# A change to a kernel

A Trainium2 kernel in Tile. Each change is traced through the code before it is run; then its result is given, and at the end why.

## The inputs

From the reference program:

~~~python
D_MODEL = 1024
BATCH = 1
SEQ = 1024
DEPTH = 1
MEM_LEN = 256
N_MIXERS = 4
GROUP_WIDTH = D_MODEL // N_MIXERS
N_HEADS = 4
HEAD_DIM = GROUP_WIDTH // N_HEADS
GLA_KEY_DIM = HEAD_DIM // 2
GLA_LOWRANK = 16
GLA_GATE_NORM = 16.0
GDN_CONV = 4
CHUNK = 64
ROPE_BASE = 10000.0
XATTN_HEADS = 4
XATTN_HEAD_DIM = D_MODEL // XATTN_HEADS
D_FF = 2816
FFN_CONV = 3
EPS = 1e-6
IN_SPLITS = (
    GROUP_WIDTH, GROUP_WIDTH, GROUP_WIDTH, GROUP_WIDTH,
    GROUP_WIDTH, GROUP_WIDTH, GROUP_WIDTH, N_HEADS, N_HEADS, GROUP_WIDTH,
    N_HEADS * GLA_KEY_DIM, N_HEADS * GLA_KEY_DIM, GROUP_WIDTH, GLA_LOWRANK, GROUP_WIDTH,
    GROUP_WIDTH, GROUP_WIDTH, GROUP_WIDTH, GROUP_WIDTH,
)
IN_WIDTH = sum(IN_SPLITS)
kernel_name = 'hybrid_parallel_heads_decoder'
~~~

The reference program's inputs, by name, type and shape:

~~~text
x: float32 [1, 1024, 1024]
mem: float32 [1, 256, 1024]
positions: int32 [1, 1024]
mix_norm_w: float32 [1, 1024]
w_in: float32 [1, 1024, 3864]
gdn_conv_w: float32 [1, 4, 768]
gdn_a_log: float32 [1, 4]
gdn_dt_bias: float32 [1, 4]
gdn_norm_w: float32 [1, 64]
gla_gk_up: float32 [1, 16, 128]
gla_gk_bias: float32 [1, 128]
gla_norm_w: float32 [1, 64]
hgrn_lb_logits: float32 [1, 256]
hgrn_norm_w: float32 [1, 64]
w_out: float32 [1, 1024, 1024]
xattn_norm_w: float32 [1, 1024]
mem_norm_w: float32 [1024]
xattn_wq: float32 [1, 1024, 1024]
xattn_wk: float32 [1, 1024, 1024]
xattn_wv: float32 [1, 1024, 1024]
xattn_wo: float32 [1, 1024, 1024]
ffn_norm_w: float32 [1, 1024]
ffn_up: float32 [1, 1024, 5632]
ffn_conv_w: float32 [1, 3, 5632]
ffn_down: float32 [1, 2816, 1024]
final_norm_w: float32 [1024]
~~~

## The kernel

This version passes the check below. Parts that the changes do not touch are left out, as marked.

~~~python
import math
from contextlib import ExitStack
import numpy as np
import concourse.bass as bass
import concourse.tile as tile
from concourse import bass_utils, mybir
F32 = mybir.dt.float32
F32R = mybir.dt.float32r
I32 = mybir.dt.int32
AF = mybir.ActivationFunctionType
ALU = mybir.AluOpType
AX = mybir.AxisListType
PSUM = bass.MemoryType.PSUM
DRAM = bass.MemoryType.DRAM
P = 128
T = 1024
D = 1024
NK = 8
C = 64
NG = 4
GT = 256
HD = 64
EPS = 1e-6
DFF = 2816
MEM = 256
_COLS = {}
def _consts():
    parts = []
    at = 0
    def add(name, a):
        nonlocal at
        a = np.asarray(a, np.float32).reshape(P, -1)
        _COLS[name] = (at, at + a.shape[1])
        at += a.shape[1]
        parts.append(a)
# ... lines 36 to 49 left out
    dec = np.where(rel[:, None] >= 0, np.exp(lgn[:, :, None] * np.maximum(rel, 0)[:, None]), 0.0)
    add("dec", dec * HD ** -0.5)
    add("qdec", np.exp(lgt[:, :, None] * (c + 1.0)[None, None]))
    add("kdec", np.exp(lgn * (C - 1.0 - i64)[:, None]) * HD ** -0.5)
    add("cdec", np.exp(lgt * C))
    fr = (10000.0 ** (-np.arange(0, HD, 2) / HD)).astype(np.float32)
    add("freq", fr[i32])
    add("sgn", np.where(i64 < 32, -1.0, 1.0))
# ... lines 58 to 68 left out
    add("sel", np.tile(np.concatenate(sel, 1), (4, 1)))
# ... lines 70 to 72 left out
NCONST = _consts().shape[1]
class Kern:
    pass
def bc(ap, axis, n):
    u = ap.unsqueeze(axis)
    s = list(u.shape)
    s[axis] = n
    return u.to_broadcast(s)
def tt(e, out, a, b, op):
    e.tensor_tensor(out=out, in0=a, in1=b, op=op)
def setup(K, tc, ctx, consts):
    nc = K.nc = tc.nc
    K.tc = tc
    K.cp = ctx.enter_context(tc.tile_pool(name="cpool", bufs=1, reuse_waits="tile"))
    K.dp = ctx.enter_context(tc.tile_pool(name="dpool", bufs=1, space=DRAM))
    ct = K.cp.tile([P, NCONST], F32, name="consts")
    nc.sync.dma_start(out=ct, in_=consts)
    K.ct = ct
    K.c = lambda n: ct[:, _COLS[n][0]:_COLS[n][1]]
    K.eps = K.c("eps")
def mx(K, name):
    return K.px.tile([P, 512], F32, tag="mx", name=name)
def mm(K, out, l, r, start=True, stop=True):
    K.nc.tensor.matmul(out, lhsT=l, rhs=r, start=start, stop=stop)
def rsqrt(K, out, x, scale):
    K.nc.scalar.activation(out, x, AF.Ln, bias=K.eps, scale=scale)
    K.nc.scalar.activation(out, out, AF.Exp, scale=-0.5)
def rsqrt_few(K, y, t, x, scale):
    V = K.nc.vector
    V.tensor_scalar(x, x, scale, EPS, op0=ALU.mult, op1=ALU.add)
    V.tensor_scalar(y.bitcast(I32), x.bitcast(I32), 1, None, op0=ALU.logical_shift_right)
    V.tensor_scalar(y.bitcast(I32), y.bitcast(I32), -1, 0x5F3759DF, op0=ALU.mult, op1=ALU.add)
    for _ in range(3):
        tt(V, t, y, y, ALU.mult)
        V.scalar_tensor_tensor(t, t, -0.5, x, op0=ALU.mult, op1=ALU.mult)
        V.scalar_tensor_tensor(y, t, 1.5, y, op0=ALU.add, op1=ALU.mult)
HT = [slice(0, 64), slice(64, 128)]
HN = [slice(64, 128), slice(0, 64)]
class Thread:
    def __init__(self, K, name, psum, pool, bufs):
        self.K, self.name, self.psum, self.pool, self.bufs = K, name, psum, pool, bufs
    def mx(self, name):
        return self.psum.tile([P, 512], F32, tag="mx", name=name)
    def tile(self, shape, tag, name=None, dt=F32):
        return self.pool.tile(shape, dt, tag=self.name + tag, name=name or tag, bufs=self.bufs.get(tag, 1))
def pairs(t):
    return t.rearrange("p (a t) -> p a t", a=2)
def chunks(t):
    return t.rearrange("p (a n c) -> p a n c", a=2, c=C)
def flat(t):
    return t.rearrange("p a t -> p (a t)")
def units(t):
    return flat(t).rearrange("p (u c) -> p u c", c=C)
def unit(src, u):
    return src[:, u // 4, (u % 4) * C:(u % 4) * C + C]
def natural(th, src, name):
    ps = th.mx(name)
    for u in range(8):
        for h in range(2):
            mm(th.K, ps[HN[h], u * 64:u * 64 + 64], unit(src, u), th.K.c("id")[:, HT[h]])
    return ps
def group_load(th, src, g, tag):
    t = th.tile([P, 2, GT], tag)
    th.K.nc.sync.dma_start(out=t, in_=src.rearrange("a p t -> p a t")[:, :, g * GT:(g + 1) * GT])
    return t
def swap_load(th, src, g, tag):
    t = th.tile([P, 2, GT], tag)
    for b in range(4):
        th.K.nc.sync.dma_start(out=t[b * 32:b * 32 + 32],
                               in_=src[:, (b ^ 1) * 32:(b ^ 1) * 32 + 32, g * GT:(g + 1) * GT].rearrange("a p t -> p a t"))
    return t
def value_load(th, st, zv, g):
    for h in range(2):
        for p in range(2):
            c0 = (2 * p + h) * HD
            th.K.nc.sync.dma_start(
                out=st[h][HN[h], p * GT:p * GT + GT].rearrange("t (n x) -> t n x", x=HD),
                in_=zv[g * GT:(g + 1) * GT, c0:c0 + HD].rearrange("(n t) x -> t n x", t=C))
def out_norm(th, ops, o, g, gate=None):
    K = th.K
    V = K.nc.vector
    y = th.tile([P, 512], "on")
    K.nc.scalar.square(y, ops)
    s = th.tile([P, 3, 8], "ons")
    V.tensor_reduce(s[:, 0], y.rearrange("p (u x) -> p u x", x=HD), axis=AX.X, op=ALU.add)
    rsqrt_few(K, s[:, 1], s[:, 2], s[:, 0], 1.0 / HD)
    v = lambda t: t.rearrange("p (u x) -> p u x", x=HD)
    tt(V, v(y), v(ops), bc(s[:, 1], 2, HD), ALU.mult)
    if gate is not None:
        t = th.tile([P, 2, 256], "gt")
        K.nc.sync.dma_start(out=t, in_=gate[g * GT:(g + 1) * GT, :].rearrange("(i t) c -> t i c", t=P))
        tt(K.nc.gpsimd, y, y, flat(t), ALU.mult)
    K.nc.sync.dma_start(out=o[g * GT:(g + 1) * GT, :].rearrange("(i t) c -> t i c", t=P),
                        in_=y.rearrange("p (i c) -> p i c", i=2))
def mix_tiles(th):
    st = th.tile([P, 2, 512], "st")
    mv = th.tile([P, 2, 512], "mv")
    return [st[:, h] for h in range(2)], [mv[:, h] for h in range(2)]
def out_product(th, st, mv, o, g, order=range(8), gate=None):
    ops = th.mx("ops")
    for u in order:
        us = slice(u * 64, u * 64 + 64)
        p, n = u // 4, u % 4
        for h in range(2):
            c0 = n // 2 * 256 + (2 * p + h) * HD
            mm(th.K, ops[n % 2 * 64:n % 2 * 64 + 64, c0:c0 + HD], mv[h][:, us], st[h][:, us])
    out_norm(th, ops, o, g, gate)
def gdn_gates(K, G_, th, ab, alog, dtb):
    nc = K.nc
    V, S_ = nc.vector, nc.scalar
# ... lines 183 to 185 left out
    t = th.tile([64, 2, C], "ab")
    V.tensor_copy(t, pt[0:64, 0:P].rearrange("r (s c) -> r s c", c=C))
    ba, bb = t[0:32], t[32:64]
    hc = th.tile([4, 2], "hc")
# ... lines 190 to 192 left out
    al = th.tile([32, 2], "al")
# ... lines 194 to 196 left out
    x, e, d, s, gc = (th.tile([32, 2, C], n) for n in ("x", "e", "d", "s", "gc"))
    V.tensor_scalar(x, ba, al[:, 1:2], None, op0=ALU.add)
    S_.activation(e, x, AF.Abs)
    S_.activation(e, e, AF.Exp, scale=-1.0)
    V.tensor_scalar(d, e, 2.0, None, op0=ALU.add)
    V.reciprocal(d, d)
# ... lines 203 to 209 left out
    V.scalar_tensor_tensor(s, x, 0.0, s, op0=ALU.max, op1=ALU.add)
# ... lines 211 to 213 left out
    G_.dgc = K.dp.tile([2, 32, C], F32, name="dgc")
# ... lines 215 to 228 left out
def exp_ratio(K, R, first, second, mask):
    G = K.nc.gpsimd
    tt(G, R, first, second, ALU.subtract)
    R3 = R if len(R.shape) == 3 else R.rearrange("p a n c -> p (a n) c")
    tt(G, R3, R3, bc(K.c(mask), 1, 8), ALU.add)
    K.nc.scalar.activation(R, R, AF.Exp)
def gdn_conv(K, G_, th, n, p, convw, done):
    nc = K.nc
    V, S_, G = nc.vector, nc.scalar, nc.gpsimd
    i = "qkv".index(n) * 2 + p
    w = [convw[:, j * 6 + i:j * 6 + i + 1] for j in range(4)]
    z = th.tile([P, T + 3], "z")
    G.memset(z[:, 0:3], 0.0)
    def evac(hf, acc):
        o = hf * 512
        tt(V, z[:, o + 3:o + 515], acc, K.rbc[hf], ALU.mult)
        c_ = th.tile([P, 512], "c")
        S_.mul(c_, z[:, o + 3:o + 515], w[3])
        for j in (2, 1, 0):
            V.scalar_tensor_tensor(c_, z[:, o + j:o + j + 512], w[j], c_, op0=ALU.mult, op1=ALU.add)
        S_.activation(c_, c_, AF.Silu)
        if n != "v":
            sq = th.tile([P, 512], "sq")
            S_.square(sq, c_)
            ss = th.mx("ss")
            mm(K, ss, K.c("bd"), sq)
            rsqrt(K, sq, ss, 1.0)
            V.scalar_tensor_tensor(c_, c_, HD ** -0.5 if n == "q" else 1.0, sq, op0=ALU.mult, op1=ALU.mult)
        if n != "v":
            nc.sync.dma_start(out=done[n][p, :, o:o + 512], in_=c_)
        if n != "q":
            ps = th.mx("nat")
            for i in range(4):
                nc.tensor.transpose(ps[:, i * P:(i + 1) * P], c_[:, i * P:(i + 1) * P], K.c("id"))
            t = th.tile([P, 512], "cn")
            S_.copy(t, ps)
            nc.sync.dma_start(out=done["n" + n][o:o + 512, p * P:(p + 1) * P].rearrange("(i t) c -> t i c", t=P),
                              in_=t.rearrange("p (i c) -> p i c", c=P))
        if n == "k":
            u0 = p * 16 + hf * 8
            kk = th.mx("kk")
            for u in range(8):
                us = slice(u * 64, u * 64 + 64)
                for h in range(2):
                    mm(K, kk[HN[h], us], c_[HT[h], us], c_[HT[h], us])
            sp = th.tile([P, 8, C], "spr")
            for h in range(2):
                nc.sync.dma_start(out=sp[HN[h]], in_=G_.dgc[h:h + 1, u0:u0 + 8, :].to_broadcast([64, 8, C]))
            R = th.tile([P, 8, C], "R")
            exp_ratio(K, R, bc(G_.gcp[:, u0:u0 + 8], 2, C), sp, "r1m")
            tt(G, R, R, bc(G_.betp[:, u0:u0 + 8], 2, C), ALU.mult)
            A = th.pool.tile([P, 8, C], F32, tag=f"A{p}{hf}", name=f"A{p}{hf}")
            tt(V, A, kk.rearrange("p (u c) -> p u c", c=C), R, ALU.mult)
            G_.A[p * 2 + hf] = A
    return evac
def gdn_solve(K, G_, th):
    nc = K.nc
    V, G = nc.vector, nc.gpsimd
    A = G_.A
    da = K.dp.tile([2, 2, 32, 32, 32], F32, name="da")
    for q in range(4):
        for e in range(4):
            nc.sync.dma_start(out=da[q // 2, q % 2, e * 8:e * 8 + 8].rearrange("u i j -> i u j"),
                              in_=A[e][q * 32:q * 32 + 32, :, q % 2 * 32:q % 2 * 32 + 32])
    N = th.tile([P, 32, 32], "g4", "N")
    nc.sync.dma_start(out=N, in_=da.rearrange("h b u i j -> (h b u) i j"))
    TT = th.tile([P, 32, 32], "g4", "TT")
    G.memset(TT, 0.0)
    G.memset(TT.rearrange("p a b -> p (a b)")[:, 0:1024:33], 1.0)
    pr = th.tile([P, 32, 32], "g4", "pr")
    for i in range(1, 32):
        tt(V, pr[:, :i, :i], TT[:, :i, :i], bc(N[:, i, :i], 1, i), ALU.mult)
        V.tensor_reduce(TT[:, :i, i], pr[:, :i, :i], axis=AX.X, op=ALU.add, negate=True)
    Tn = th.tile([P, 32, 32], "g4", "Tn")
    G.tensor_copy(Tn, TT.rearrange("p c r -> p r c"))
    out = []
    for t, name in ((Tn, "dn"), (TT, "dt")):
        dd = K.dp.tile([2, 2, 32, 32, 32], F32, name=name)
        nc.sync.dma_start(out=dd.rearrange("h b u i j -> (h b u) i j"), in_=t)
        c_ = th.tile([P, 32, 32], "g4", "c" + name)
        for q in range(4):
            nc.sync.dma_start(out=c_[q * 32:q * 32 + 32], in_=dd[q // 2, q % 2].rearrange("u i j -> i u j"))
        out.append(c_)
    Dn, Dt = out
    tb = G_.tb
    for e in range(4):
        eu = slice(e * 8, e * 8 + 8)
        wps, zps = th.mx("wps"), th.mx("zps")
        W = th.tile([P, 8, 32], "W")
        for h in range(2):
            lo, hi = slice(h * 64, h * 64 + 32), slice(h * 64 + 32, h * 64 + 64)
            for u in range(8):
                mm(K, wps[lo, u * 32:u * 32 + 32], A[e][hi, u, 0:32], Dt[hi, e * 8 + u, :])
            V.tensor_copy(W[lo], wps[lo, 0:256].rearrange("p (u j) -> p u j", j=32))
            for u in range(8):
                mm(K, zps[lo, u * 32:u * 32 + 32], Dn[lo, e * 8 + u, :], W[lo, u, :])
            V.tensor_scalar(tb[lo, eu, 32:64], zps[lo, 0:256].rearrange("p (u j) -> p u j", j=32),
                            -1.0, None, op0=ALU.mult)
            G.tensor_copy(tb[lo, eu, 0:32], Dt[lo, eu, :])
            G.tensor_copy(tb[hi, eu, 32:64], Dt[hi, eu, :])
            G.memset(tb[hi, eu, 0:32], 0.0)
def gdn_scan(K, G_, th, done, o, gate):
    nc = K.nc
    V, S_, G = nc.vector, nc.scalar, nc.gpsimd
    us = lambda t, g: t.rearrange("p (a n) -> p a n", a=2)[:, :, g * 4:g * 4 + 4]
    us4 = lambda t, g: bc(us(t, g), 3, C)
    def spread(g, at):
        t = th.tile([P, 2, 4, C], "gsp")
        for h in range(2):
            row = G_.dgc[h:h + 1].rearrange("o (a n) c -> o a n c", a=2)[:, :, g * 4:g * 4 + 4, :]
            nc.sync.dma_start(out=t[at[h]], in_=row.to_broadcast([64, 2, 4, C]))
        return t
    stat = lambda: (lambda t: [t[:, h] for h in range(2)])(th.tile([P, 2, 512], "st"))
# ... lines 342 to 344 left out
    for g in range(NG):
        kg, qg = (group_load(th, done[n], g, "ld" + n) for n in "kq")
        kt, bv = (th.tile([P, 2, 4, C], n) for n in ("kt", "bv"))
# ... lines 348 to 350 left out
        cd = th.tile([P, 2, 4], "cd")
        S_.activation(cd, gct[:, :, :, C - 1], AF.Exp)
        ktf = th.tile([P, 2, 4], "ktf")
# ... lines 354 to 357 left out
        mv_ = th.tile([P, 2, 512], "mv")
# ... lines 359 to 363 left out
        for n in range(4):
# ... lines 365 to 369 left out
            X = th.tile([P, 2, C], "X")
# ... lines 371 to 381 left out
            if n == 1:
# ... lines 383 to 386 left out
                R = th.tile([P, 2, 4, C], "R")
                exp_ratio(K, R, gcn, us4(G_.gcp, g), "r2m")
                E = th.tile([P, 2, 4, C], "E")
# ... lines 390 to 396 left out
            Sd = th.tile([P, 2, C], "Sd")
# ... lines 398 to 409 left out
def state_and_output(th, g, kn, F, carry, st, mv, o, hist):
    K = th.K
# ... lines 412 to 418 left out
    for n in range(4):
# ... lines 420 to 422 left out
        for p in range(2):
            nc.vector.scalar_tensor_tensor(dst[:, p, m, :], hist[:, p, n, :], F(p, n), kv4[:, p, n, :],
                                           op0=ALU.mult, op1=ALU.add)
    for h in range(2):
# ... lines 427 to 430 left out
def rope_tables(K, positions, th):
    nc = K.nc
    V, S_ = nc.vector, nc.scalar
    pi = th.tile([P, T], "g4", "pos", dt=I32)
    nc.sync.dma_start(out=pi, in_=positions.to_broadcast([P, T]))
    pf = th.tile([P, T], "g4", "posf")
    V.tensor_copy(pf, pi)
    V.tensor_scalar(pf, pf, K.c("freq"), None, op0=ALU.mult)
    magic = 1.5 * 2 ** 23
    c1 = 6.28125
    c2 = float(np.float32(np.float32((2 * math.pi - c1) * 2 ** 21).astype(np.int64) / 2.0 ** 21))
    c3 = float(np.float32(2 * math.pi - c1 - c2))
    lim = float(np.float32(3.1415925))
    out = K.dp.tile([2, P, T], F32, name="rope")
    for i, (turn, add) in enumerate(((0.25, math.pi / 2), (0.0, 0.0))):
        n = th.tile([P, T], "g4", "n")
        r = th.tile([P, T], "g4", "r")
        V.tensor_scalar(n, pf, 1.0 / (2 * math.pi), turn, op0=ALU.mult, op1=ALU.add)
        V.tensor_scalar(n, n, magic, magic, op0=ALU.add, op1=ALU.subtract)
        V.scalar_tensor_tensor(r, n, -c1, pf, op0=ALU.mult, op1=ALU.add)
        V.scalar_tensor_tensor(r, n, -c2, r, op0=ALU.mult, op1=ALU.add)
        V.scalar_tensor_tensor(r, n, -c3, r, op0=ALU.mult, op1=ALU.add)
        if add:
            V.tensor_scalar(r, r, add, lim, op0=ALU.add, op1=ALU.min)
            V.tensor_scalar(r, r, -lim, None, op0=ALU.max)
            S_.activation(r, r, AF.Sin)
        else:
            V.tensor_scalar(r, r, -lim, lim, op0=ALU.max, op1=ALU.min)
            S_.activation(r, r, AF.Sin, scale=K.c("sgn"))
        nc.sync.dma_start(out=out[i], in_=r)
    return out
def retention(K, th, zq, zk, zv, rope, o):
    nc = K.nc
    V, S_, G = nc.vector, nc.scalar, nc.gpsimd
    hist = th.tile([P, 2, 4, C], "hist")
    G.memset(hist[:, :, 0, :], 0.0)
    qdec = pairs(K.c("qdec"))
    cdec = K.c("cdec")
    for g in range(NG):
        cs = th.tile([P, 2, GT], "l3")
        nc.sync.dma_start(out=cs, in_=rope.rearrange("a p t -> p a t")[:, :, g * GT:(g + 1) * GT])
        rot = []
        for z, tag, stag in ((zk, "l1", "tot"), (zq, "v", "ST")):
            x = group_load(th, z, g, tag)
            y = swap_load(th, z, g, stag)
            tt(V, x, x, bc(cs[:, 0], 1, 2), ALU.mult)
            tt(G, y, y, bc(cs[:, 1], 1, 2), ALU.mult)
            tt(V, x, x, y, ALU.add)
            rot.append(x)
        kg, qg = rot
        st, mv = mix_tiles(th)
        value_load(th, st, zv, g)
        yield
        sp = th.mx("sp")
        for u in range(8):
            for h in range(2):
                mm(K, sp[HN[h], u * 64:u * 64 + 64], unit(kg, u)[HT[h]], unit(qg, u)[HT[h]])
        dec = bc(pairs(K.c("dec")), 2, 4)
        for h in range(2):
            tt(V, chunks(mv[h])[HN[h]], chunks(sp)[HN[h]], dec[HN[h]], ALU.mult)
            tt(G, chunks(mv[h])[HT[h]], qg.rearrange("p a (n c) -> p a n c", c=C)[HT[h]],
               bc(qdec, 2, 4)[HT[h]], ALU.mult)
        yield
        kps = natural(th, kg, "kps")
        kn = th.tile([P, 512], "kn")
        for p in range(2):
            S_.mul(kn[:, p * GT:p * GT + GT], kps[:, p * GT:p * GT + GT], K.c("kdec")[:, p:p + 1])
        carry = th.tile([P, 2, 4, C], "hist") if g < NG - 1 else None
        yield
        yield from state_and_output(th, g, kn, lambda p, n: cdec[:, p:p + 1], carry, st, mv, o, hist)
        hist = carry
def blocks(t, m):
    return t.rearrange("p u (b s m) -> p u b s m", s=2, m=m)
LEVELS = (1, 2, 4, 8, 16, 32)
def level_mask(K, i, m):
    return K.c("lm")[:, i * 32:i * 32 + 32].bitcast(I32).rearrange("p (b m) -> p b m", m=m)
def totals(th, f, nu):
    tots = [f]
    t = th.tile([P, nu * C], "tot")
    at = 0
    n = nu * 32
    while n >= nu:
        prev = tots[-1].rearrange("p (b s) -> p b s", s=2)
        cur = t[:, at:at + n]
        tt(th.K.nc.gpsimd, cur, prev[:, :, 0], prev[:, :, 1], ALU.mult)
        tots.append(cur)
        at += n
        n //= 2
    return tots
def next_level(K, Qd, Kt, tot, m):
    Qb = Qd.rearrange("p h u (b s m) -> p h (u b) s m", s=2, m=m)[:, :, :, 1, :]
    Kb = Kt.rearrange("p u (b s m) -> p (u b) s m", s=2, m=m)[:, :, 0, :]
    tb = tot.rearrange("p (b s) -> p b s", s=2)
    tt(K.nc.vector, Qb, Qb, bc(bc(tb[:, :, 0], 2, m), 1, Qb.shape[1]), ALU.mult)
    tt(K.nc.gpsimd, Kb, Kb, bc(tb[:, :, 1], 2, m), ALU.mult)
def gated(K, th, nh, load_q, load_k, load_f, zv, o):
    nc = K.nc
    V, S_, G = nc.vector, nc.scalar, nc.gpsimd
# ... lines 529 to 535 left out
    hist = th.tile([P, na, 4, C], "hist")
    G.memset(hist[:, :, 0, :], 0.0)
    q_bufs = [th.tile([P, nh, nu, C], n) for n in ("st", "mv")]
# ... lines 539 to 541 left out
    for g in range(NG):
# ... lines 543 to 546 left out
        v = th.tile([P, 2, 256], "v")
        nc.sync.dma_start(out=v, in_=zv[g * GT:(g + 1) * GT, :].rearrange("(i t) c -> t i c", t=P))
        tot = totals(th, f, nu)
        ST = th.tile([P, 8, C], "ST")
# ... lines 551 to 577 left out
        kn = th.tile([P, na * 2, P], "kn")
        S_.copy(kn, kps[:, 0:na * 256].rearrange("p (b c) -> p b c", c=P))
        kv = [th.mx("kv") for _ in range(2)]
        for u, (a, n) in enumerate(where):
            for h in range(nh):
                x0 = (a * nh + h) * HD
                c0 = (a * 2 + n // 2) * HD
                mm(K, kv[n % 2][hr[h], c0:c0 + HD], kn[half[u], a * 2 + n // 2, hr[h]], v[half[u], n // 2, x0:x0 + HD])
        carry = th.tile([P, na, 4, C], "hist") if g < NG - 1 else None
        F = tot[6]
        for n in range(4):
# ... lines 589 to 591 left out
            for a in range(na):
                c0 = (a * 2 + n // 2) * HD
                u = a * 4 + n
                V.scalar_tensor_tensor(dst[:, a, m, :], hist[:, a, n, :], F[:, u:u + 1], kv[n % 2][:, c0:c0 + HD],
                                       op0=ALU.mult, op1=ALU.add)
        yield
        ops = th.mx("ops")
        for u, (a, n) in enumerate(where):
            for h in range(nh):
                x0 = (a * nh + h) * HD
                r = ops[half[u], n // 2 * 256 + x0:n // 2 * 256 + x0 + HD]
                mm(K, r, Qd[:, h, u, :], hist[:, a, n, :], True, False)
                mm(K, r, ST[half[u], block[u] + h, :], v[half[u], n // 2, x0:x0 + HD], False, True)
        out_norm(th, ops, o, g)
        hist = carry
        yield
def hgrn(K, th, zq, zf, zk, zv, o):
    def load_q(dst, h, g):
        K.nc.sync.dma_start(out=dst.rearrange("p (a n) c -> p a (n c)", a=2),
                            in_=zq.rearrange("a p t -> p a t")[HT[h], :, g * GT:(g + 1) * GT])
    return gated(K, th, 2, load_q, lambda g: units(group_load(th, zk, g, "l1")),
                 lambda g: flat(group_load(th, zf, g, "l3")), zv, o)
def gla_gates(K, th, lrn, gkup, gkb, f):
    nc = K.nc
    V, S_ = nc.vector, nc.scalar
    for hf in range(2):
        sl = slice(hf * 512, hf * 512 + 512)
        ps = th.mx("lrp")
        for i in range(4):
            nc.tensor.transpose(ps[0:16, i * P:(i + 1) * P], lrn[:, hf * 4 + i, :], K.c("id"))
        lr = th.tile([16, 512], "st", "lr")
        V.tensor_copy(lr, ps[0:16, :])
        yp = th.mx("yp")
        mm(K, yp, gkup, lr)
        e = th.tile([P, 512], "mv", "e")
        ny = f[:, sl]
        V.tensor_scalar(ny, yp, -1.0, gkb, op0=ALU.mult, op1=ALU.add)
        V.tensor_scalar(e, ny, 40.0, None, op0=ALU.min)
        S_.activation(e, e, AF.Exp)
        S_.activation(e, e, AF.Ln, bias=1.0)
        tt(V, e, e, ny, ALU.max)
        S_.activation(ny, e, AF.Exp, scale=-1.0 / 16)
        yield
def gla(K, th, zqk, zv, f, o):
    def load_q(dst, h, g):
        K.nc.sync.dma_start(out=dst.rearrange("p n c -> p (n c)"), in_=zqk[0, h * 32:h * 32 + 32, g * GT:(g + 1) * GT])
    def load_k(g):
        t = th.tile([P, 4, C], "l1")
        K.nc.sync.dma_start(out=t.rearrange("p n c -> p (n c)"), in_=zqk[1, :, g * GT:(g + 1) * GT])
        return t
    return gated(K, th, 4, load_q, load_k, lambda g: f[:, g * GT:(g + 1) * GT], zv, o)
def interleave(*chains):
    chains = [iter(c) for c in chains]
    while chains:
        for c in list(chains):
            try:
                next(c)
            except StopIteration:
                chains.remove(c)
class Pool:
    def __init__(self, pool, bufs):
        self.pool, self.bufs = pool, bufs
    def tile(self, shape, dt, tag, name):
        return self.pool.tile(shape, dt, tag=tag, name=name, bufs=self.bufs.get(tag, 1))
def split(K, src, hi, lo, g=None, eng=None):
    nc = K.nc
    if g is None:
        nc.scalar.copy(hi, src)
        tt(nc.vector, lo, src, hi.bitcast(F32), ALU.subtract)
    else:
        nc.scalar.mul(hi, src, g)
        nc.vector.scalar_tensor_tensor(lo, src, g, hi.bitcast(F32), op0=ALU.mult, op1=ALU.subtract)
class Split:
    def __init__(self, hi, lo):
        self.hi, self.lo = hi, lo
    def __getitem__(self, k):
        return Split(self.hi[k], self.lo[k])
def weights(K, shape, loads):
    raw = K.wp.tile([P] + shape, F32, tag="raw", bufs=2, name="raw")
    loads(raw)
    s = Split(*(K.wp.tile([P] + shape, F32R, tag=n, bufs=K.wbufs, name=n) for n in ("whi", "wlo")))
    split(K, raw, s.hi, s.lo)
    return s
def wcols(K, w, c0):
    def loads(raw):
        K.nc.sync.dma_start(out=raw, in_=w[:, c0:c0 + P].rearrange("(k p) n -> p k n", p=P))
    return weights(K, [NK, P], loads)
def mm3(K, outs, w, xs, first, last):
    nc = K.nc
    for o, x in zip(outs, xs):
        nc.tensor.matmul(o, lhsT=w.hi, rhs=x.hi, start=first, stop=False)
        nc.tensor.matmul(o, lhsT=w.hi, rhs=x.lo, start=False, stop=False)
    for o, x in zip(outs, xs):
        nc.tensor.matmul(o, lhsT=w.lo, rhs=x.hi, start=False, stop=last)
def project(K, w, xs, evac, name):
    for hf in range(len(xs[0])):
        acc = K.pm.tile([P, 512], F32, tag="mm", name=name)
        for k in range(NK):
            mm3(K, [acc], w[:, k, :], [xs[k][hf]], k == 0, k == NK - 1)
        evac(hf, acc)
def wrows(K, w, c0, n=256):
    parts = []
    for kh in range(2):
        def loads(raw):
            K.nc.sync.dma_start(out=raw, in_=w[kh * 512:kh * 512 + 512, c0:c0 + n].rearrange("(k p) n -> p k n", p=P))
        parts.append(weights(K, [4, n], loads))
    return parts
def project_nat(K, ws, xs, evac, name, each=2):
    n = ws[0].hi.shape[2]
    for j in range(len(xs) // each):
        acc = K.pm.tile([P, 512], F32, tag="mm", name=name)[:, 0:each * n].rearrange("p (t n) -> p t n", n=n)
        for t in range(each):
            for k in range(NK):
                mm3(K, [acc[:, t, :]], xs[each * j + t][k], [ws[k // 4][:, k % 4, :]], k == 0, k == NK - 1)
        evac(j, acc)
def new_x(pool):
    return [Split(pool.tile([P, 4, NK, P], F32R, tag="h", name=f"xh{hf}"),
                  pool.tile([P, 4, NK, P], F32R, tag="h", name=f"xl{hf}")) for hf in range(2)]
def by_half(x):
    return [[x[hf][:, :, k, :] for hf in range(len(x))] for k in range(NK)]
def by_tile(x):
    return [[x[i // 4][:, i % 4, k, :] for k in range(NK)] for i in range(8)]
def new_h(pool):
    t = [Split(pool.tile([P, NK, 512], F32R, tag="h", name=f"hh{hf}"),
               pool.tile([P, NK, 512], F32R, tag="h", name=f"hl{hf}")) for hf in range(2)]
    return [[t[hf][:, k, :] for hf in range(2)] for k in range(NK)]
def gained(K, t, ps, g, hi, lo):
    t = t[:, 0:g.shape[1] * ps.shape[2]].rearrange("p (n m) -> p n m", n=g.shape[1])
    tt(K.nc.vector, t, ps, bc(g, 2, ps.shape[2]), ALU.mult)
    K.nc.scalar.copy(hi, t)
    tt(K.nc.gpsimd, lo, t, hi.bitcast(F32), ALU.subtract)
def spread_rows(K, pool, r, n, bank, dst):
    ps = bank("rb")
    for j in range(n):
        dg = pool.tile([P, P], F32, tag="dg", bufs=2, name="dg")
        K.nc.vector.tensor_scalar(dg, K.c("id"), r[:, j:j + 1], None, op0=ALU.mult)
        mm(K, ps[:, j * P:(j + 1) * P], K.c("ones"), dg)
    K.nc.vector.tensor_copy(dst, ps[:, 0:n * P])
def start(K, sp, x, xT, h, gain, r8, rbc, banks):
    nc = K.nc
    s = sp.tile([P, 2, 8], F32, name="ssx")
    xs = []
    for i in range(8):
        t = sp.tile([P, D], F32, tag="x", bufs=4, name="x")
        nc.sync.dma_start(out=t, in_=x[i * P:(i + 1) * P, :])
        xs.append(t)
    for i in range(8):
        st = sp.tile([P, NK, P], F32, tag="st", bufs=2, name="st")
        for kh in range(2):
# ... lines 741 to 746 left out
            gained(K, sp.tile([P, 512], F32, tag="gd", bufs=2, name="gd"), ps, gain[:, ks], d.hi, d.lo)
            nc.scalar.copy(st[:, ks], ps)
        nc.sync.dma_start(out=xT[i // 4][:, i % 4], in_=st)
        sq = sp.tile([P, D], F32, tag="sqn", name="sqn")
        nc.scalar.activation(sq, xs[i], AF.Square, accum_out=s[:, 0, i:i + 1])
        if i % 4 == 3:
            hf = i // 4
            e = slice(hf * 4, hf * 4 + 4)
            rsqrt_few(K, r8[:, e], s[:, 1, e], s[:, 0, e], 1.0 / D)
            spread_rows(K, sp, r8[:, e], 4, banks[0], rbc[hf])
def memory(K, sp, mem, wk, wv, gm, banks):
    nc = K.nc
    mT = Split(sp.tile([P, NK, 256], F32R, name="mTh"), sp.tile([P, NK, 256], F32R, name="mTl"))
    s = sp.tile([P, 3, 2], F32, name="ssm")
    for i in range(2):
        m = sp.tile([P, D], F32, name=f"m{i}")
        nc.sync.dma_start(out=m, in_=mem[i * P:(i + 1) * P, :])
        for j in range(2):
# ... lines 765 to 768 left out
            gained(K, sp.tile([P, 512], F32, tag="gd", bufs=2, name="gd"), ps.rearrange("p (k t) -> p k t", t=P), gm[:, 4 * j:4 * j + 4], d.hi, d.lo)
        sq = sp.tile([P, D], F32, tag="sqn", name="sqn")
        nc.scalar.activation(sq, m, AF.Square, accum_out=s[:, 0, i:i + 1])
    r = s[:, 1]
    rsqrt_few(K, r, s[:, 2], s[:, 0], 1.0 / D)
    rb = sp.tile([P, 256], F32, name="rbm")
    spread_rows(K, sp, r, 2, banks[0], rb)
    res = []
    for w_, name in ((wk, "kd"), (wv, "vd")):
        dst = K.dp.tile([4, P, 512], F32, name=name)
        for j in range(4):
            ps = K.pm.tile([P, 512], F32, tag="mm", name="kps")
# ... lines 781 to 784 left out
            t = sp.tile([P, 512], F32, tag="kv", bufs=3, name="kv")
            tt(nc.vector, pairs(t), pairs(ps), bc(rb, 1, 2), ALU.mult)
            nc.sync.dma_start(out=dst[j], in_=t)
        res.append(dst)
    return res
def head_part(K, d, hd):
    return weights(K, [2, 256], lambda raw: K.nc.sync.dma_start(out=raw, in_=d[hd].rearrange("p (n m) -> p n m", n=2)))
def query_keys(K, pool, kd, wq, g, out, hd):
    nc = K.nc
    ks = head_part(K, kd, hd)
    wt = []
    for n in range(2):
        raw = K.wp.tile([P, NK, P], F32, tag="raw", bufs=2, name="raw")
        nc.sync.dma_start(out=raw, in_=wq[:, (2 * hd + n) * P:(2 * hd + n + 1) * P].rearrange("(k p) n -> p k n", p=P))
        s = Split(*(K.wp.tile([P, D], F32R, tag=e, bufs=K.wbufs, name=e) for e in ("whi", "wlo")))
        for j in range(2):
            ps = K.pm.tile([P, 512], F32, tag="mm", name="wqt")
            for k in range(4):
                nc.tensor.transpose(ps[:, k * P:(k + 1) * P], raw[:, 4 * j + k, :], K.c("id"))
            split(K, ps, s.hi[:, j * 512:(j + 1) * 512], s.lo[:, j * 512:(j + 1) * 512])
        wt.append(s)
    for j in range(4):
        acc = K.pm.tile([P, 512], F32, tag="mm", name="wqk")
        for i in range(2):
            k = 2 * j + i
            for n in range(2):
                mm3(K, [acc[:, i * 256:(i + 1) * 256]], wt[n][:, k * P:(k + 1) * P], [ks[:, n, :]], n == 0, n == 1)
        t = pool.tile([P, 2, 256], F32, tag="zev", bufs=3, name="zev")
        for i in range(2):
            nc.scalar.mul(t[:, i], acc[:, i * 256:(i + 1) * 256], g[:, 2 * j + i:2 * j + i + 1])
        nc.sync.dma_start(out=out.rearrange("(k p) n -> p k n", p=P)[:, 2 * j:2 * j + 2, hd * 256:(hd + 1) * 256], in_=t)
def values_out(K, pool, vd, wo, out, hd):
# ... lines 817 to 820 left out
    for m in range(2):
        acc = [K.pm.tile([P, 512], F32, tag="mm", name="vwo") for _ in range(2)]
        for n in range(2):
            mm3(K, acc, vs[:, n, m * P:(m + 1) * P], [ws[n][:, 0:512], ws[n][:, 512:1024]], n == 0, n == 1)
        for c in range(2):
            t = pool.tile([P, 2, 256], F32, tag="zev", bufs=3, name="zev")
            nc.scalar.copy(flat(t), acc[c])
            nc.sync.dma_start(out=out[(2 * hd + m) * P:(2 * hd + m + 1) * P, c * 512:(c + 1) * 512], in_=flat(t))
class Sums:
    def __init__(self, K, pool):
        self.K, self.pool = K, pool
        self.acc = [None, None]
    def add(self, hf, t):
        nc = self.K.nc
        sq = self.pool.tile([P, 512], F32, tag="w", name="sq")
        nc.scalar.square(sq, t)
        if self.acc[hf] is None:
            self.acc[hf] = self.pool.tile([P, 512], F32, tag=f"acc{hf}", name=f"acc{hf}")
            nc.gpsimd.tensor_copy(self.acc[hf], sq)
        else:
            tt(nc.gpsimd, self.acc[hf], self.acc[hf], sq, ALU.add)
    def rstd(self, hf, rbc):
        K = self.K
        V = K.nc.vector
# ... lines 845 to 849 left out
        t = self.pool.tile([P, 512], F32, tag="w", name="nt")
# ... lines 851 to 854 left out
    def rstd_nat(self, hf, r):
        K = self.K
        ps = mx(K, "rps")
        for i in range(4):
            mm(K, ps[:, i:i + 1], self.acc[hf][:, i * P:(i + 1) * P], K.c("ones")[:, 0:1])
        s = self.pool.tile([P, 2, 4], F32, tag="rs", name="rs")
        K.nc.vector.tensor_copy(s[:, 0], ps[:, 0:4])
        rsqrt_few(K, r, s[:, 1], s[:, 0], 1.0 / D)
def hybrid(tc, consts, x, mem, positions, mix_norm_w, w_in, gdn_conv_w, gdn_a_log, gdn_dt_bias, gdn_norm_w,
           gla_gk_up, gla_gk_bias, gla_norm_w, hgrn_lb_logits, hgrn_norm_w, w_out, xattn_norm_w, mem_norm_w,
           xattn_wq, xattn_wk, xattn_wv, xattn_wo, ffn_norm_w, ffn_up, ffn_conv_w, ffn_down, final_norm_w, out):
    ctx = ExitStack()
    K = Kern()
    with ctx:
        setup(K, tc, ctx, consts)
        nc = tc.nc
        V, S_, G = nc.vector, nc.scalar, nc.gpsimd
        x, mem, out = x[0], mem[0], out[0]
        rbc = K.rbc = [K.cp.tile([P, 512], F32, name=f"rbc{hf}") for hf in range(2)]
        r8 = K.cp.tile([P, 8], F32, name="r8")
        psums = ExitStack()
        K.pm = psums.enter_context(tc.tile_pool(name="pm", bufs=2, space=PSUM, reuse_waits="tile"))
        pa, pb, pc = (psums.enter_context(tc.tile_pool(name="p" + n, bufs=2, space=PSUM, reuse_waits="tile")) for n in "abc")
        ident = K.c("id")
        rows = K.cp.tile([64, P], F32, name="rows")
# ... lines 880 to 895 left out
        bank = lambda pool: (lambda name: pool.tile([P, 512], F32, tag="mx", name=name))
        ps = bank(pc)("cols")
        nc.tensor.transpose(ps[:, 0:64], rows, ident[0:64, 0:64])
        cols = K.cp.tile([P, 64], F32, name="cols")
        V.tensor_copy(cols, ps[:, 0:64])
        col = lambda name: cols[:, at[name][0]:at[name][1]]
        h1p = ctx.enter_context(tc.tile_pool(name="h1p", bufs=4, reuse_waits="tile"))
        wts = ExitStack()
        K.wp = wts.enter_context(tc.tile_pool(name="wp", bufs=1, reuse_waits="tile"))
        K.wbufs = 3
        xT = K.dp.tile([2, P, 4, NK, P], F32, name="xT")
        xp = new_x(h1p)
        with tc.tile_pool(name="sp", bufs=1, side="right", reuse_waits="tile") as sp:
# ... lines 909 to 911 left out
        gkup = K.cp.tile([16, P], F32, name="gkup")
        nc.sync.dma_start(out=gkup, in_=gla_gk_up[0])
        gx = K.cp.tile([P, NK], F32, name="gx")
        V.tensor_scalar(gx, col("xattn"), 1.0 / 16, None, op0=ALU.mult)
        qkd, vod = (K.dp.tile([D, D], F32, name=n) for n in ("qkd", "vod"))
        small_c = K.cp.tile([P, 8], F32, name="small_c")
# ... lines 918 to 928 left out
        mp = phase.enter_context(tc.tile_pool(name="mp", bufs=1, side="right", reuse_waits="tile"))
        tB = Thread(K, "b", pb, mp, {"hist": 2})
        G_ = Kern()
        G_.tb = mp.tile([P, 32, C], F32, name="tb")
        G_.gb = mp.tile([P, 96], F32, name="gb")
        G_.A = [None] * 4
        def to_dram(dst, post=None, scale=1.0):
            def evac(hf, acc):
                t = mp.tile([P, 512], F32, tag="zev", bufs=3, name="zev")
                V.scalar_tensor_tensor(t, acc, scale, rbc[hf], op0=ALU.mult, op1=ALU.mult)
                (post or (lambda t, d: nc.sync.dma_start(out=d, in_=t)))(t, (dst, slice(hf * 512, hf * 512 + 512))
                                                                        if post else dst[:, hf * 512:(hf + 1) * 512])
            return evac
        def in_proj(c0, name, scale=(1.0, 1.0)):
            z = K.dp.tile([2, P, T], F32, name="z_" + name)
            for j in range(2):
                project(K, wcols(K, w_in[0], c0 + j * P), h, to_dram(z[j], scale=scale[j]), "z" + name)
            return z
        tokens = lambda dst, j, n: dst[j * n:(j + 1) * n, :].rearrange("(i t) c -> t i c", t=P)
        def nat_proj(c0, name, evac):
            def to_tile(j, acc):
                evac(j, acc, mp.tile([P, 2, 256], F32, tag="zev", bufs=3, name="zev"))
            project_nat(K, wrows(K, w_in[0], c0), ht, to_tile, "n" + name)
        def scaled(t, acc, i0, func):
            for i in range(t.shape[1]):
                S_.activation(t[:, i], acc[:, i], func, scale=r8[:, i0 + i:i0 + i + 1])
        def val_proj(c0, name):
            z = K.dp.tile([T, 256], F32, name="z_" + name)
            def evac(j, acc, t):
                scaled(t, acc, 2 * j, AF.Copy)
                nc.sync.dma_start(out=tokens(z, j, GT), in_=t)
            nat_proj(c0, name, evac)
            return z
        def wide_proj(c0, n, part, func, few, dst, name):
            def evac(i, acc):
                t = mp.tile([P, 1, 256], F32, tag="zev", bufs=3, name="zev")
                scaled(t, acc[:, :, part], i, func)
                nc.sync.dma_start(out=tokens(dst, i, P), in_=t)
                rest = slice(0, part.start) if part.start else slice(part.stop, n)
                for d, sl in few(i, rest):
                    S_.activation(d, acc[:, 0, sl], AF.Copy, scale=r8[:, i:i + 1])
            project_nat(K, wrows(K, w_in[0], c0, n), ht, evac, name, each=1)
        o_d = {m: K.dp.tile([T, 256], F32, name=f"o{m}") for m in (0, 2, 3)}
        p_d = K.dp.tile([T, 768], F32, name="p_d")
        p_of = lambda m: p_d[:, (m - 1) * 256:m * 256]
        gb_d = K.dp.tile([T, 256], F32, name="gb_d")
        with tc.tile_pool(name="gp", bufs=1, side="right", reuse_waits="tile") as gp:
            tA = Thread(K, "a", pa, gp, {"c": 2, "sq": 2, "g4": 4, "z": 2})
            ab = gp.tile([P, 2, 8, 4], F32, name="ab")
            wide_proj(1792, 264, slice(8, 264), AF.Silu,
                      lambda i, sl: [(ab[:, e, i, :], slice(e * 4, e * 4 + 4)) for e in range(2)], gb_d, "nba")
            gdn_gates(K, G_, tA, ab.rearrange("p e i h -> p (e i h)"), gdn_a_log, gdn_dt_bias)
            done = {n: K.dp.tile([2, P, T], F32, name="gdn_" + n) for n in "qk"}
            done.update({n: K.dp.tile([T, 256], F32, name="gdn_" + n) for n in ("nk", "nv")})
            for n, c0 in (("k", 1280), ("q", 1024), ("v", 1536)):
                for p in range(2):
                    project(K, wcols(K, w_in[0], c0 + p * P), h,
                            gdn_conv(K, G_, tA, n, p, col("conv"), done), "z" + n)
            rope = rope_tables(K, positions, tA)
            gdn_solve(K, G_, tA)
            zf, zkk = (K.dp.tile([2, P, T], F32, name="z_" + n) for n in ("df", "dk"))
            for p in range(2):
                def gate(t, at_, p=p):
                    dst, sl = at_
                    k_ = mp.tile([P, 512], F32, tag="zev", bufs=3, name="zev")
                    S_.activation(k_, t, AF.Sigmoid, scale=-1.0)
                    S_.activation(t, t, AF.Sigmoid)
                    G.tensor_scalar(k_, k_, oml[:, p:p + 1], None, op0=ALU.mult)
                    G.tensor_scalar(t, t, oml[:, p:p + 1], lb[:, p:p + 1], op0=ALU.mult, op1=ALU.add)
                    nc.sync.dma_start(out=zkk[p][:, sl], in_=k_)
                    nc.sync.dma_start(out=dst[:, sl], in_=t)
                project(K, wcols(K, w_in[0], 3096 + p * P), h, to_dram(zf[p], gate), "zdf")
            zdq, zdv = in_proj(2840, "dq"), val_proj(3352, "di")
        with tc.tile_pool(name="gq", bufs=1, side="right", reuse_waits="tile") as gq:
            tA = Thread(K, "a", pa, gq, {"gsp": 2, "st": 2})
            tC = Thread(K, "c", pc, gq, {"hist": 2})
            f = gq.tile([P, T], F32, name="f")
            lrn = gq.tile([P, 8, 16], F32, name="lrn")
            interleave(gdn_scan(K, G_, tA, done, p_of(1), gb_d), hgrn(K, tB, zdq, zf, zkk, zdv, o_d[3]))
            zqk = in_proj(2056, "cqk", (32 ** -0.5, 1.0))
            zcv = K.dp.tile([T, 256], F32, name="z_cv")
            wide_proj(2312, 272, slice(0, 256), AF.Copy, lambda i, sl: [(lrn[:, i, :], sl)], zcv, "ncv")
            rk, rq, rv = in_proj(256, "rk"), in_proj(0, "rq"), val_proj(512, "rv")
            for hd in range(4):
                query_keys(K, mp, kd, xattn_wq[0], gx, qkd, hd)
            def chain_c():
                yield from gla_gates(K, tC, lrn, gkup, gkb, f)
                yield from gla(K, tC, zqk, zcv, f, o_d[2])
            interleave(chain_c(), retention(K, tB, rq, rk, rv, rope, o_d[0]))
            gains = K.cp.tile([P, 6], F32, name="gains")
            for m, name in enumerate(("gdn_n", "gla_n", "hgrn_n")):
                V.tensor_copy(gains[:, 2 * m:2 * m + 2], col(name).to_broadcast([P, 2]))
            om = []
            def gated_out(m):
                def evac(j, acc, t):
                    scaled(t, acc, 2 * j, AF.Silu)
                    o_ = mp.tile([P, 2, 256], F32, tag="zev", bufs=3, name="oev")
                    nc.sync.dma_start(out=o_, in_=tokens(o_d[m], j, GT))
                    tt(V, t, t, o_, ALU.mult)
                    if m:
                        nc.sync.dma_start(out=tokens(p_of(m), j, GT), in_=t)
                        return
                    ps = tA.mx("ot")
                    for i in range(2):
                        for k in range(2):
# ... lines 1034 to 1044 left out
            for i in range(8):
                t = (tA, tB, tC)[i % 3].tile([P, 768], "st" if i % 2 else "mv", "pg")
                nc.sync.dma_start(out=t, in_=p_d[i * P:(i + 1) * P, :])
                for e in range(2):
                    ps = (tB, tC)[e].mx("pt")
                    for k in range(3):
                        nc.tensor.transpose(ps[:, k * P:(k + 1) * P], t[:, (e * 3 + k) * P:(e * 3 + k + 1) * P], ident)
                    d = om[i // 4][:, i % 4, 2 + e * 3:5 + e * 3, :]
                    gained(K, (tB, tC)[e].tile([P, 512], "v", "gd"), ps[:, 0:3 * P].rearrange("p (k t) -> p k t", t=P),
# ... lines 1054 to 1058 left out
        K.wp = wts2.enter_context(tc.tile_pool(name="wp2", bufs=1, reuse_waits="tile"))
        K.wbufs = 2
        K.pm = ctx.enter_context(tc.tile_pool(name="pm2", bufs=4, space=PSUM, reuse_waits="tile"))
        K.px = ctx.enter_context(tc.tile_pool(name="px", bufs=4, space=PSUM, reuse_waits="tile"))
        att = ExitStack()
        hp2 = att.enter_context(tc.tile_pool(name="h2p", bufs=4, side="right", reuse_waits="tile"))
        ap_ = Pool(att.enter_context(tc.tile_pool(name="att", bufs=1, side="right", reuse_waits="tile")),
                   {"w": 12, "sm": 4})
        h = new_h(hp2)
        hT = [K.dp.tile([NK, P, T], F32, name=f"hT{i}") for i in range(2)]
        sums = Sums(K, ap_)
        r = ap_.tile([P, 8], F32, tag="r", name="r")
        xs = by_half(om)
        qk = []
        for hf in range(2):
            for k in range(NK):
                def evac(_, acc, k=k):
                    t = ap_.tile([P, 512], F32, tag="w", name="t")
                    nc.sync.dma_start(out=t.rearrange("p (i t) -> p i t", t=P), in_=xT[hf][:, :, k, :])
                    residual(K, t, acc, hT[0][k][:, hf * 512:(hf + 1) * 512], h[k][hf], sums, hf)
# ... lines 1079 to 1087 left out
        K.wp = ctx.enter_context(tc.tile_pool(name="wp3", bufs=1, reuse_waits="tile"))
        ffn(K, ctx, h, rbc, ffn_up[0], ffn_conv_w, ffn_down[0], hT[1], final_norm_w, out)
def residual(K, t, acc, dst, hk, sums, hf, g=None):
    nc = K.nc
    tt(nc.vector, t, acc, t, ALU.add)
    nc.sync.dma_start(out=dst, in_=t)
    split(K, t, hk.hi, hk.lo, g)
    sums.add(hf, t)
def new_qk(pool):
    return Split(*(pool.tile([P, NK, 512], F32R, tag="h", name="qk" + e) for e in "hl"))
def load_qk(K, dst, qkd, e, j):
    raw = K.wp.tile([P, 2, 512], F32, tag="raw", bufs=2, name="raw")
    K.nc.sync.dma_start(out=raw, in_=qkd[j * 256:(j + 1) * 256, e * 512:(e + 1) * 512].rearrange("(k p) n -> p k n", p=P))
    split(K, raw, dst.hi[:, 2 * j:2 * j + 2], dst.lo[:, 2 * j:2 * j + 2])
def cross_attention(K, ap_, h1p, hp2, h, r, qk, qkd, vod, hT, gain, rbc):
    nc = K.nc
    V, S_ = nc.vector, nc.scalar
    pT = []
    for hf in range(2):
        todo = []
        for e in range(2):
# ... lines 1109 to 1112 left out
            for i in range(4):
                acc = K.pm.tile([P, 512], F32, tag="mm", name="sc")
# ... lines 1115 to 1117 left out
                sm = ap_.tile([P, 2, 2], F32, tag="sm", name="sm")
# ... lines 1119 to 1121 left out
                pr = ap_.tile([P, 2, 256], F32, tag="w", name="pr")
                for t in range(2):
                    S_.activation(pr[:, t], a[:, t], AF.Exp, bias=sm[:, 0, t:t + 1], scale=ri,
                                  accum_out=sm[:, 1, t:t + 1])
                V.reciprocal(sm[:, 1], sm[:, 1])
# ... lines 1127 to 1129 left out
        x = Split(*(hp2.tile([P, 4, NK, P], F32R, tag="h", name="pT" + n) for n in "hl"))
# ... lines 1131 to 1142 left out
    for hf in range(2):
        for k in range(NK):
            def evac(_, acc, k=k):
                t = ap_.tile([P, 512], F32, tag="w", name="t")
                cs = slice(hf * 512, (hf + 1) * 512)
                nc.sync.dma_start(out=t, in_=hT[0][k][:, cs])
                residual(K, t, acc, hT[1][k][:, cs], h[k][hf], sums, hf, gain[:, k:k + 1])
# ... lines 1150 to 1152 left out
def ffn(K, ctx, h, rbc, up, conv_w, down, hT, final_w, out):
    nc = K.nc
    V, S_, G = nc.vector, nc.scalar, nc.gpsimd
    fp = Pool(ctx.enter_context(K.tc.tile_pool(name="fp", bufs=1, reuse_waits="tile")),
              {"rw": 2, "res": 2, "z": 2, "u": 5, "hid": 16, "wd": 4, "ss": 2})
    ident = K.c("id")
    wbc = fp.tile([P, D], F32, tag="wbc", name="wbc")
    nc.sync.dma_start(out=wbc, in_=final_w.rearrange("(a d) -> a d", a=1).to_broadcast([P, D]))
    taps = fp.tile([P, 3, 44], F32, tag="taps", name="taps")
    cw = conv_w[0].rearrange("t (n c) -> t n c", c=P)
    ps = mx(K, "tp")
    for j in range(3):
        rw = fp.tile([44, P], F32, tag="rw", name="rw")
# ... lines 1166 to 1168 left out
    acc_o = fp.tile([P, 8, D], F32, tag="out", name="out")
    for hf in range(2):
        for k in range(NK):
            t = fp.tile([P, 512], F32, tag="res", name="res")
# ... lines 1173 to 1177 left out
    def conv_tile(n, name):
        z = fp.tile([P, T + 2], F32, tag="z", name="z" + name)
        G.memset(z[:, 0:2], 0.0)
        res = []
        def evac(hf, acc):
            o = hf * 512
            tt(V, z[:, 2 + o:2 + o + 512], acc, rbc[hf], ALU.mult)
            u = fp.tile([P, 512], F32, tag="u", name="u" + name)
            S_.mul(u, z[:, 2 + o:2 + o + 512], taps[:, 2, n:n + 1])
            for j in (1, 0):
                V.scalar_tensor_tensor(u, z[:, j + o:j + o + 512], taps[:, j, n:n + 1], u, op0=ALU.mult, op1=ALU.add)
            res.append(u)
        project(K, wcols(K, up, n * P), h, evac, "u" + name)
        return res
    def hidden(f):
        gate = conv_tile(f, "g")
        val = conv_tile(22 + f, "v")
        hid = []
        for hf in range(2):
            S_.activation(gate[hf], gate[hf], AF.Silu)
            tt(V, gate[hf], gate[hf], val[hf], ALU.mult)
            s = Split(fp.tile([P, 512], F32R, tag="hid", name="hidh"), fp.tile([P, 512], F32R, tag="hid", name="hidl"))
            split(K, gate[hf], s.hi, s.lo)
            hid.append(s)
        return hid
    def down_proj(fs, hids, last):
        ws = []
        for n, f in enumerate(fs):
            raw = K.wp.tile([P, D], F32, tag="raw", bufs=2, name="raw")
            nc.sync.dma_start(out=raw, in_=down[f * P:(f + 1) * P, :])
            if n < 2:
                s = Split(*(fp.tile([P, D], F32R, tag="wd", name=e) for e in ("wdh", "wdl")))
            else:
                s = Split(*(K.wp.tile([P, D], F32R, tag=e, bufs=K.wbufs, name=e) for e in ("whi", "wlo")))
# ... lines 1212 to 1214 left out
        for i in range(8):
            hf, ts = i // 4, slice(i % 4 * P, i % 4 * P + P)
            ss = fp.tile([P, 4], F32, tag="ss", name="ss")
            acc = [K.pm.tile([P, 512], F32, tag="mm", name="dn") for _ in range(2)]
            for j in range(n):
                mm3(K, acc, hids[j][hf][:, ts], [ws[j][:, 0:512], ws[j][:, 512:1024]], j == 0, j == n - 1)
            for ch in range(2):
                d = acc_o[:, i, ch * 512:ch * 512 + 512]
                tt(V, d, acc[ch], d, ALU.add)
                if last:
                    sq = fp.tile([P, 512], F32, tag="res", name="sq")
                    S_.activation(sq, d, AF.Square, accum_out=ss[:, ch:ch + 1])
            if last:
                tt(V, ss[:, 0:1], ss[:, 0:1], ss[:, 1:2], ALU.add)
                rsqrt_few(K, ss[:, 2:3], ss[:, 3:4], ss[:, 0:1], 1.0 / D)
                V.scalar_tensor_tensor(acc_o[:, i], acc_o[:, i], ss[:, 2:3], wbc, op0=ALU.mult, op1=ALU.mult)
                nc.sync.dma_start(out=out[i * P:(i + 1) * P, :], in_=acc_o[:, i])
# ... lines 1232 to 1239 left out
_INS = ["x", "mem", "positions", "mix_norm_w", "w_in", "gdn_conv_w", "gdn_a_log", "gdn_dt_bias", "gdn_norm_w",
# ... lines 1241 to 1243 left out
def kernel(**inputs):
# ... lines 1245 to 1248 left out
    for name in ["consts"] + _INS:
        a = _consts() if name == "consts" else np.ascontiguousarray(inputs[name])
        arrays[f"in_{name}"] = a
        args.append(nc.dram_tensor(f"in_{name}", a.shape, mybir.dt.from_np(a.dtype), kind="ExternalInput").ap())
    args.append(nc.dram_tensor("out_h", (1, T, D), F32, kind="ExternalOutput").ap())
# ... lines 1254 to 1258 left out
~~~

## The check

Each version is built for the chip and then run in the instruction-level simulator with its race detector on. The run must end, and the outputs must be finite and agree with the reference within bounds. A version can fail by a data race, a semaphore race, a deadlock, NaN or inf, wrong values, a read of memory that it has not written, or a refusal by the build. The simulator fills memory that was never written with NaN and refuses most reads of bytes that still belong to an earlier tile. Tile gives a tile its slot at its first write; tiles of one tag take their slots in the order in which the code first writes them, while other ready work may be reordered; a deadlock over slots is found when the kernel is built.

## Change 1, to the kernel above

~~~diff
--- before.py
+++ after.py
@@ -97,8 +97,8 @@
 def rsqrt(K, out, x, scale):
     K.nc.scalar.activation(out, x, AF.Ln, bias=K.eps, scale=scale)
     K.nc.scalar.activation(out, out, AF.Exp, scale=-0.5)
-def rsqrt_few(K, y, t, x, scale):
-    V = K.nc.vector
+def rsqrt_few(K, y, t, x, scale, eng=None):
+    V = eng or K.nc.vector
     V.tensor_scalar(x, x, scale, EPS, op0=ALU.mult, op1=ALU.add)
     V.tensor_scalar(y.bitcast(I32), x.bitcast(I32), 1, None, op0=ALU.logical_shift_right)
     V.tensor_scalar(y.bitcast(I32), y.bitcast(I32), -1, 0x5F3759DF, op0=ALU.mult, op1=ALU.add)
@@ -155,7 +155,7 @@
     K.nc.scalar.square(y, ops)
     s = th.tile([P, 3, 8], "ons")
     V.tensor_reduce(s[:, 0], y.rearrange("p (u x) -> p u x", x=HD), axis=AX.X, op=ALU.add)
-    rsqrt_few(K, s[:, 1], s[:, 2], s[:, 0], 1.0 / HD)
+    rsqrt_few(K, s[:, 1], s[:, 2], s[:, 0], 1.0 / HD, K.nc.gpsimd)
     v = lambda t: t.rearrange("p (u x) -> p u x", x=HD)
     tt(V, v(y), v(ops), bc(s[:, 1], 2, HD), ALU.mult)
     if gate is not None:
~~~

### Trace

1. Hunk 1 gives `rsqrt_few` a parameter `eng=None` and sets `V = eng or K.nc.vector`; all of its arithmetic goes through `V`. Hunk 2 passes `K.nc.gpsimd` from `out_norm`, with `s[:, 1]`, `s[:, 2]`, `s[:, 0]`, each [128, 8] fp32 in the tile tagged `ons`. No shape, tag, buffer count or loop changes.

2. Which calls move? Other printed callers, such as `rsqrt_few(K, r8[:, e], s[:, 1, e], s[:, 0, e], 1.0 / D)`, pass no engine, so `eng` is None and VectorE stays. `out_norm` passes an engine object, which `or` selects unless the object is falsy; were it falsy, VectorE would run as before. Only `out_norm` moves, and it is reached from `out_product`, from `gated`, and perhaps from lines left out.

3. Does GpSimd now touch PSUM? The Trainium skill's PSUM page rules that out for GpSimd. In `out_norm`, `ops` is the PSUM tile; it is read by `K.nc.scalar.square(y, ops)` and by `tt(V, v(y), v(ops), bc(s[:, 1], 2, HD), ALU.mult)`. The `V` there is `out_norm`'s own local, `V = K.nc.vector`, so both reads stay on ScalarE and VectorE. The moved operands are slices of `s = th.tile([P, 3, 8], "ons")`, taken from `th.pool`, which is SBUF. That closes the question.

4. Who writes the moved operands? `V.tensor_reduce(s[:, 0], ...)` fills all 8 columns. The first moved op rewrites x in place from those. The shift writes y = `s[:, 1]`; the multiply-add reads y and rewrites it; `tt(V, t, y, y, ALU.mult)` writes t = `s[:, 2]` before `scalar_tensor_tensor(t, t, -0.5, x, ...)` reads it. Three trips repeat this over 8 elements per partition. No first read precedes a write.

5. Are the engine crossings ordered? There are two: VectorE's reduce to the first GpSimd op, and GpSimd's last y to VectorE's final multiply. Both go through the tracked tile `s`, so Tile records the dependencies and emits the semaphores. Consecutive Pool instructions are no barrier between Q7 cores, as the skill's GPSIMD page warns. Here each op keeps partition p to partition p, so each core rereads only its own 16 partitions. A wait on a same-engine dependency is also Tile's to place.

6. Could the new crossing form a cycle? `ons` has one buffer per thread unless `bufs` names it; the printed dictionaries name `c`, `sq`, `g4`, `z`, `gsp`, `st`, `hist`, not `ons`. For g = 0 the tile is released after VectorE's multiply; g = 1 takes its slot at the next reduce, and g = 3 likewise. The chain is reduce, GpSimd, multiply, release. The later gate multiply on GpSimd, `tt(K.nc.gpsimd, y, y, flat(t), ALU.mult)`, comes after the chain in code order, so nothing earlier waits on it. PSUM `ops` is held a little longer, but its release still depends only on earlier work.

7. Are the instructions legal on GpSimd? `tensor_scalar` with two ops already runs there: `G.tensor_scalar(t, t, oml[:, p:p + 1], lb[:, p:p + 1], ...)`. `tensor_tensor` does too. New there are the int32 `logical_shift_right` and `scalar_tensor_tensor`. The Trainium skill does not say whether Pool takes those two, so an engine restriction at build remains the open risk.

8. Do the values hold? The shift by 1 must be a raw-bit operation; x is positive, so it halves the bit pattern. The second op forms `y * -1 + 0x5F3759DF`. With fp32 arithmetic, numbers near 2^30 round by about 64 units, a relative error near 1e-5 in the seed. Exact integer arithmetic gives the seed itself. Either feeds three Newton steps: 3.4% goes to about 0.17%, then about 5e-6, then fp32 rounding. Both readings converge.

9. Is there contention harm? The shared SBUF port pair is a lock that delays an instruction and does not alter data. The DMAs of `out_norm` are issued from `nc.sync`, so no descriptor work joins the Pool queue.

10. Weighing: data flow, memory access, ordering and convergence all close. The riskiest new access is VectorE's read of `s[:, 1]` after GpSimd's write, closed by Tile's dependency on `s`. What remains is legality of the shift and of `scalar_tensor_tensor` on Pool, for which no printed line gives a refusal. The forecast is a pass, with a build refusal as the main alternative.

Verdict before the run: it passes the check (chance of passing: 54 in 100).

### Result

The version was refused by the build.

~~~text
AssertionError: tensor_scalar on nc.gpsimd: op0=logical_shift_right and op1=bypass must each be one of bypass, add, subtract, mult, max, min, is_equal, is_gt, is_ge, is_le, is_lt, the Pool engine's TENSOR_SCALAR op set (neuron-cc: NCC_IXCG966 "Instruction engine check failed (Pool)"; a bit-vector op pair is a Vector-engine-only form there, NCC_IBIR766). not_equal and the bit-vector ops run on nc.vector.tensor_scalar; divide, pow, mod and abs_max on neither engine's tensor_scalar
  line 408, in gdn_scan: out_product(th, st, mv, o, g, order=(7, 3, 6, 2, 5, 1, 4, 0), gate=gate)
  line 179, in out_product: out_norm(th, ops, o, g, gate)
  line 158, in out_norm: rsqrt_few(K, s[:, 1], s[:, 2], s[:, 0], 1.0 / HD, K.nc.gpsimd)
  line 103, in rsqrt_few: V.tensor_scalar(y.bitcast(I32), x.bitcast(I32), 1, None, op0=ALU.logical_shift_right)
~~~

## Trying a fix

Step 7 named this open risk. Line 103, reached from line 158, puts `logical_shift_right` on `nc.gpsimd`, outside the message's list; hunk 2 sets it off. The shift needs VectorE. `scalar_tensor_tensor`, the step's other doubt, is restated in `tensor_tensor` and the listed mult and add.

~~~diff
--- before.py
+++ after.py
@@ -101,10 +101,11 @@
     V = eng or K.nc.vector
     V.tensor_scalar(x, x, scale, EPS, op0=ALU.mult, op1=ALU.add)
-    V.tensor_scalar(y.bitcast(I32), x.bitcast(I32), 1, None, op0=ALU.logical_shift_right)
+    K.nc.vector.tensor_scalar(y.bitcast(I32), x.bitcast(I32), 1, None, op0=ALU.logical_shift_right)
     V.tensor_scalar(y.bitcast(I32), y.bitcast(I32), -1, 0x5F3759DF, op0=ALU.mult, op1=ALU.add)
     for _ in range(3):
         tt(V, t, y, y, ALU.mult)
-        V.scalar_tensor_tensor(t, t, -0.5, x, op0=ALU.mult, op1=ALU.mult)
-        V.scalar_tensor_tensor(y, t, 1.5, y, op0=ALU.add, op1=ALU.mult)
+        tt(V, t, t, x, ALU.mult)
+        V.tensor_scalar(t, t, -0.5, 1.5, op0=ALU.mult, op1=ALU.add)
+        tt(V, y, y, t, ALU.mult)
 HT = [slice(0, 64), slice(64, 128)]
 HN = [slice(64, 128), slice(0, 64)]
~~~

The refused op runs on VectorE; everything left on GpSimd is `tensor_tensor` or `tensor_scalar` with mult and add. Multiplying by -0.5 is exact barring underflow, so the Newton steps keep their values. Two more crossings go through the tracked tile `s`, with no new tile or slot. The main risk is the int32 multiply-add of the seed on GpSimd, by refusal or by another conversion. A pass is likely. Chance of passing: 82 in 100.

The patched version passed the check.

The run confirms that the build takes the rest of the helper on GpSimd, the int32 multiply-add included, and that the values hold; it was not run on a chip. The patch cures the fault for the check. It gives up GpSimd for the shift and adds an instruction per Newton trip, for VectorE callers too. The rewrite of `scalar_tensor_tensor` was not tested alone, so its need is unproven.

## Why change 1 failed

The deciding rule comes from the message: the build accepts a bit-vector op in `tensor_scalar` on VectorE only. The first moved op, `V.tensor_scalar(x, x, scale, EPS, op0=ALU.mult, op1=ALU.add)`, is allowed, so the shift after it is the first to be refused.

In the passing kernel the same line stood with `V = K.nc.vector`, and that engine choice alone protected it. Whether Pool accepts `scalar_tensor_tensor` was not run.

On a chip. The build refuses this version, so no program exists and nothing reaches a chip.

The trace in hindsight. Step 7 named the shift as new on GpSimd but left the deciding question open. Step 10 went wrong: it forecast a pass because "no printed line gives a refusal", which took silence as permission.

The printed code gave a hint short of proof: the visible Pool `tensor_scalar` calls, in `gate`, use only `mult` and `add`, and the only printed shift ran on VectorE. The refusal itself needs the builder's Pool op set, which the message states.

In the patched version the shift is on VectorE, the multiply-add of the seed stays on GpSimd, and the outputs agree with the reference, in line with step 8's forecast of convergence.

Step 5's "each core rereads only its own 16 partitions" holds here, because the moved operands in `out_norm` all cover partitions from 0.

To carry over. When a change moves a helper from VectorE to GpSimd, check each instruction's op against Pool's op set; a bit-vector op such as `logical_shift_right` in `tensor_scalar` is refused there by the build.
